# A change to a kernel

A Trainium2 kernel in Tile for eight cores. Each change is traced through the code before it is run; then its result is given, and at the end why.

## The inputs

From the reference program:

~~~python
D_MODEL = 1024
BATCH = 1
SEQ = 1024
DEPTH = 2
N_MIXERS = 2
NORM_EPS = 1e-5
DILATED_GROUPS = ((128, 1), (512, 4), (2048, 16))
N_GROUPS = len(DILATED_GROUPS)
ATTN_HEADS = 8
HEAD_DIM = D_MODEL // ATTN_HEADS
ATTN_WIDTH = ATTN_HEADS * HEAD_DIM
ATTN_IN = N_GROUPS * 3 * ATTN_WIDTH
ATTN_BLOCK = 128
ROPE_THETA = 10000.0
GLA_HEADS = 4
GLA_KEY_DIM = D_MODEL // 2
GLA_VAL_DIM = D_MODEL
GLA_DK = GLA_KEY_DIM // GLA_HEADS
GLA_DV = GLA_VAL_DIM // GLA_HEADS
GLA_GATE_RANK = 16
GLA_GATE_NORMALIZER = 16.0
GLA_CHUNK = 64
GLA_IN = 2 * GLA_KEY_DIM + 2 * GLA_VAL_DIM + GLA_GATE_RANK
D_FF = 4 * D_MODEL
kernel_name = "hybrid_dilated_attn_gla_sqrelu"
_drawn_inputs = setup_float32
def setup_float32(seed: int = 0) -> dict:
    key = jax.random.key(0)
    ks = jax.random.split(key, 16)
    n_attn = (DEPTH + 1) // N_MIXERS
    n_gla = DEPTH // N_MIXERS
    def w(k, shape, fan_in):
        return jax.random.normal(k, shape, jnp.float32) * (fan_in ** -0.5)
    def gain(k, shape):
        return 1.0 + 0.02 * jax.random.normal(k, shape, jnp.float32)
    return {
        "x": jax.random.normal(ks[0], (BATCH, SEQ, D_MODEL), jnp.float32),
        "norm_mix_w": gain(ks[1], (DEPTH, D_MODEL)),
        "norm_mlp_w": gain(ks[2], (DEPTH, D_MODEL)),
        "final_norm_w": gain(ks[3], (D_MODEL,)),
        "attn_w_in": w(ks[4], (n_attn, D_MODEL, ATTN_IN), D_MODEL),
        "attn_w_out": w(ks[5], (n_attn, ATTN_WIDTH, D_MODEL), ATTN_WIDTH),
        "gla_w_in": w(ks[6], (n_gla, D_MODEL, GLA_IN), D_MODEL),
        "gla_w_gate_up": w(ks[7], (n_gla, GLA_GATE_RANK, GLA_KEY_DIM), GLA_GATE_RANK),
        "gla_b_gate": 0.02 * jax.random.normal(ks[8], (n_gla, GLA_KEY_DIM), jnp.float32),
        "gla_norm_w": gain(ks[9], (n_gla, GLA_DV)),
        "gla_w_out": w(ks[10], (n_gla, GLA_VAL_DIM, D_MODEL), GLA_VAL_DIM),
        "mlp_w_up": w(ks[11], (DEPTH, D_MODEL, D_FF), D_MODEL),
        "mlp_w_down": w(ks[12], (DEPTH, D_FF, D_MODEL), D_FF),
    }
def setup_float32(seed=0):
    import zlib
    import numpy as np
    out = dict(_drawn_inputs(seed))
    spreads = {}
    factors = {'norm_mix_w': 2.924,
     'final_norm_w': 9.054,
     'gla_b_gate': 8.0,
     'gla_norm_w': 20.291,
     'norm_mlp_w': 2.728}
    for name, (base, spread) in spreads.items():
        noise = np.random.default_rng([zlib.crc32(name.encode()), seed]).standard_normal(out[name].shape)
        drawn = base * np.exp(spread * noise) if base else spread * noise
        out[name] = __import__('jax').numpy.asarray(drawn.astype(out[name].dtype))
    for name, factor in factors.items():
        out[name] = (out[name] * factor).astype(out[name].dtype)
    return out
def setup_inputs():
    return {k: jnp.asarray(v).astype(jnp.bfloat16) for k, v in setup_float32(0).items()}
~~~

## The kernel

This version passes the check below. Parts that the changes do not touch are left out, as marked.

~~~python
import numpy as np
import ml_dtypes
import concourse.bass as bass
from concourse import mybir
from concourse.libnrt import CoreAddress, get_dma_mask_from_physical
from concourse.replica_groups import logical_to_physical_core_id
BF = mybir.dt.bfloat16
F32 = mybir.dt.float32
F16 = mybir.dt.float16
U16 = mybir.dt.uint16
ACTF = mybir.ActivationFunctionType
ALU = mybir.AluOpType
AX = mybir.AxisListType
NEG = -1e30
EPS = 1e-5
NCORES = 8
def input_shard_spec():
    return {}
def _const_table():
    p = np.arange(128)[:, None]
    f = np.arange(128)[None, :]
    cols = {}
    parts = []
    off = 0
    def put(name, a):
        nonlocal off
        cols[name] = (off, a.shape[1])
        parts.append(a.astype(np.float32))
        off += a.shape[1]
    put("ones", np.ones((128, 128)))
    put("mneg", np.full((128, 128), -1.0 / 128))
    cur = np.where(f <= p, 0.0, NEG)
    prev = np.where(f >= p, 0.0, NEG)
    dead = np.full((128, 128), NEG)
    put("mq", np.concatenate([dead, cur, prev, cur, prev, cur], 1))
    same = (p % 2 == f % 2)
    put("mq2", np.where(same & (f <= p), 0.0, NEG))
    curT = np.where(p <= f, 0.0, NEG)
    prevT = np.where(p >= f, 0.0, NEG)
    put("mt", np.concatenate([curT, prevT, curT, prevT], 1))
    put("mt2", np.where(same & (p <= f), 0.0, NEG))
    pos = np.arange(1024, dtype=np.float32)
    inv = (np.float32(10000.0) ** (-np.arange(0, 128, 2, dtype=np.float32) / 128)).astype(np.float32)
    ang = pos[None, :] * inv[:, None]
    cos, sin = np.cos(ang), np.sin(ang)
    rope = np.concatenate([(p == f).astype(np.float32), np.concatenate([cos, cos], 0), np.concatenate([sin, -sin], 0)], 1).astype(np.float16)
    g = 1.0 / 16
    mbh = np.where((f >= 64) & (p >= 64) & (p <= f), g, 0.0) - np.where((f < 64) & (p > f) & (p < 64), g, 0.0)
    put("mbh", mbh)
    put("mend", np.where(p > f, g, 0.0))
    put("mcol", np.concatenate([np.where(p[:, :1] < 64, g, 0.0), np.full((128, 1), g)], 1))
    put("tri", np.where(p <= f, 1.0, 0.0))
    table = np.concatenate(parts, 1).astype(ml_dtypes.bfloat16)
    return table, cols, rope
def win(ap, dims, off=0):
    return bass.AP(tensor=ap.tensor, offset=ap.offset + off, ap=[list(ap.ap[0])] + [list(d) for d in dims])
def kernel(tc, ins, outs):
    nc = tc.nc
    PE, V, A, G, S = nc.tensor, nc.vector, nc.scalar, nc.gpsimd, nc.sync
    pid = nc.partition_id()
    table_np, cols, rope_np = _const_table()
    table = nc.inline_tensor(table_np, name="ctab")
    rtab = nc.inline_tensor(rope_np, name="ropetab")
    W = table_np.shape[1]
    x_d = ins["x"][0]
    out_d = outs[0][0]
    win_d = ins["attn_w_in"][0].rearrange("(k p) (c h d) -> p k c h d", p=128, c=9, h=8)
    A.preload_act_table_set("natural_log_exp_and_others")
    from contextlib import ExitStack
    with ExitStack() as st:
        const = st.enter_context(tc.sbuf_pool(name="const", bufs=1))
        ring = st.enter_context(tc.sbuf_pool(name="ring", bufs=13))
        glb = st.enter_context(tc.sbuf_pool(name="glb", bufs=1))
        acc = st.enter_context(tc.psum_pool(name="acc", bufs=4))
        wk = st.enter_context(tc.psum_pool(name="wk", bufs=4))
        def bank(pool=wk, dt=F32, name="bk"):
            return pool.tile([128, 512 if dt == F32 else 1024], dt, name=name, tag=pool.name if hasattr(pool, "name") else "b")
        def accb(dt=F32):
            return acc.tile([128, 512 if dt == F32 else 1024], dt, name="accb", tag="accb")
        def wkb(dt=F32):
            return wk.tile([128, 512 if dt == F32 else 1024], dt, name="wkb", tag="wkb")
        ct = const.tile([128, W], BF, name="ct")
        def C(name, a=0, b=None):
            o, n = cols[name]
            return ct[:, o + a:o + (n if b is None else b)]
        ct16 = const.tile([128, 128 + 2048], F16, name="ct16")
        ident16, cos_t, sin_t = ct16[:, 0:128], ct16[:, 128:1152], ct16[:, 1152:2176]
        identb = const.tile([128, 128], BF, name="identb")
        ident = identb[:]
        dmas = []
        gated = []
        sent = [None]
        GATED = 29
        pieces = []
        def slot(shape, dt=BF):
            return ring.tile(shape, dt, name="wp", tag="wp")
        def after(late_, first, why):
            tc.add_manual_dep(late_.ins, first.ins.name, mybir.DependencyInfo(mybir.DependencyClass.Sync, mybir.DependencyReason.DATA), reason=why)
        def stream(src, shape):
            t = slot(shape)
            d = S.dma_start(out=t[:], in_=src)
            if len(dmas) >= 2:
                after(d, dmas[-2], "few loads in flight")
            dmas.append(d)
            if len(dmas) == GATED + 1:
                gated.append(d)
            return t
        plan = []
        def rows_piece(w, i):
            return w.rearrange("(q k p) n -> q p k n", k=4, p=128)[i], [128, 4, 1024]
        def cols_piece(w, a):
            return w.rearrange("(k p) n -> p k n", p=128)[:, :, a:a + 512], [128, 8, 512]
# ... lines 113 to 128 left out
        def load_next():
            nonlocal plan_pos
            nm, i, src, shape = plan[plan_pos]
            got[nm, i] = stream(src, shape)
            plan_pos += 1
        attn_stack = ExitStack()
        ap_ = attn_stack.enter_context(tc.sbuf_pool(name="attn", bufs=1))
        rot = attn_stack.enter_context(tc.sbuf_pool(name="rot", bufs=3))
        xs = [slot([128, 4, 1024]) for _ in range(2)]
        xt = [xs[i // 4][:, i % 4, :] for i in range(8)]
        ws = [slot([128, 4, 8, 128]) for _ in range(2)]
        hslots = [slot([128, 4, 1024], F16) for _ in range(2)]
        order = [(2, 0), (2, 1), (1, 0), (1, 1), (0, 0), (0, 1), (2, 2), (1, 2), (0, 2)]
        wq = {gc: (ws[i // 4][:, i % 4, :, :] if i < 8 else ap_.tile([128, 8, 128], BF, name="wlast")[:]) for i, gc in enumerate(order)}
        nrow = const.tile([128, 128], BF, name="nrow")
        V.memset(nrow[:], 0.0)
        def load_x(i):
            S.dma_start(out=xt[i], in_=x_d[i * 128:(i + 1) * 128, :])
        def load_w(i):
            g, c = order[i]
            S.dma_start(out=wq[g, c], in_=win_d[:, :, g * 3 + c, bass.ds(pid, 1), :].rearrange("p k o d -> p k (o d)"))
        load_x(0)
        A.dma_start(out=ident16, in_=rtab[:, 0:128])
        A.dma_start(out=nrow[0:16, :], in_=ins["norm_mix_w"][:, :].rearrange("l (k p) -> (l k) p", p=128))
        A.dma_start(out=nrow[16:32, :], in_=ins["norm_mlp_w"][:, :].rearrange("l (k p) -> (l k) p", p=128))
        for i in range(1, 4):
            load_x(i)
        load_w(0)
        for i in range(4, 6):
            load_x(i)
        load_w(1)
        for i in range(6, 8):
            load_x(i)
        S.dma_start(out=ct16[:, 128:2176], in_=rtab[:, 128:2176])
        load_w(2)
        S.dma_start(out=ct[:], in_=table[:, :])
        for i in range(3, 9):
            load_w(i)
        V.tensor_copy(identb[:], ident16)
        xo = glb.tile([128, 1024], BF, name="xo")
        S.dma_start(out=xo[:], in_=x_d[bass.ds(pid * 128, 128), :])
        wlr = const.tile([128, 8, 128], BF, name="wlr")
        G.memset(wlr[:], 0.0)
        S.dma_start(out=wlr[:, :, 0:16], in_=ins["gla_w_in"][0].rearrange("(k p) n -> p k n", p=128)[:, :, 3072:3088])
        wup = const.tile([128, 512], BF, name="wup")
        G.memset(wup[:], 0.0)
        S.dma_start(out=wup[0:16, :], in_=ins["gla_w_gate_up"][0])
        bgb = const.tile([128, 512], BF, name="bgb")
        S.dma_start(out=bgb[:], in_=ins["gla_b_gate"][0:1, :].broadcast_to([128, 512]))
        gnb = const.tile([128, 256], BF, name="gnb")
        S.dma_start(out=gnb[:], in_=ins["gla_norm_w"][0:1, :].broadcast_to([128, 256]))
        fnb = const.tile([128, 1024], BF, name="fnb")
        S.dma_start(out=fnb[:], in_=ins["final_norm_w"][:].unsqueeze(0).broadcast_to([128, 1024]))
        ncol_ps = wkb(BF)
        PE.transpose(ncol_ps[:, 0:128], nrow[:], ident)
        ncol = const.tile([128, 32], BF, name="ncol")
        V.tensor_copy(ncol[:], ncol_ps[:, 0:32])
        epst = const.tile([128, 1], F32, name="epst")
        V.memset(epst[:], EPS)
        def rsqrt(out, ss, n):
            A.activation(out, ss, ACTF.Ln, scale=1.0 / n, bias=epst[:])
            A.activation(out, out, ACTF.Exp, scale=-0.5)
        ss0 = rot.tile([128, 8], F32, name="ss0", bufs=1)
        r0 = rot.tile([128, 8], F32, name="r0", bufs=1)
        xns, tps = {}, {}
        def squares(i):
            sq = rot.tile([128, 1024], BF, name="sq", bufs=1)
            A.activation(sq[:], xt[i], ACTF.Square, accum_out=ss0[:, i:i + 1])
        def roots(i):
            rsqrt(r0[:, i:i + 2], ss0[:, i:i + 2], 1024)
        def scale(i):
            xns[i] = rot.tile([128, 1024], F16, name="xn", bufs=4)
            (G if i % 2 else V).tensor_scalar(xns[i][:], xt[i], r0[:, i:i + 1], None, ALU.mult)
        def flip(i):
            tps[i] = wkb(F16)
            for k in range(8):
                PE.transpose(tps[i][:, k * 128:(k + 1) * 128], xns[i][:, k * 128:(k + 1) * 128], ident16)
        def place(i):
            for q in range(2):
                V.tensor_tensor(hslots[q][:, :, i * 128:(i + 1) * 128], tps[i][:, 512 * q:512 * q + 512].rearrange("p (k t) -> p k t", k=4),
                                ncol[:, 4 * q:4 * q + 4].unsqueeze(2).broadcast_to([128, 4, 128]), ALU.mult)
        hT = [hslots[k // 4][:, k % 4, :] for k in range(8)]
        qk = {}
        vt = {}
        def project_qk(g, c):
            t = ap_.tile([128, 1024], F16, name=f"qk{g}{c}")
            qk[g, c] = t
            for n in range(2):
                if g == 2:
                    ps = early[c, n]
                else:
                    ps = wkb()
                    for k in range(8):
                        PE.matmul(ps[:], wq[g, c][:, k, :], hT[k][:, n * 512:(n + 1) * 512], start=k == 0, stop=k == 7)
                raw = rot.tile([128, 512], F16, name="raw")
                A.copy(raw[:], ps[:])
                sl = slice(n * 512, (n + 1) * 512)
                tt = rot.tile([128, 512], F16, name="tt")
                V.tensor_tensor(tt[:], raw[:], cos_t[:, sl], ALU.mult)
                uu = rot.tile([128, 512], F16, name="uu")
                V.tensor_tensor(uu[0:64, :], raw[64:128, :], sin_t[64:128, sl], ALU.mult)
                V.tensor_tensor(uu[64:128, :], raw[0:64, :], sin_t[0:64, sl], ALU.mult)
                V.tensor_tensor(t[:, sl], tt[:], uu[:], ALU.add)
        def tok_ap(base, g, t):
            if g == 0:
                return base[:, t * 128:(t + 1) * 128]
            if g == 1:
                r, n = divmod(t, 2)
                return win(base, [[4, 128]], r + 512 * n)
            return win(base, [[8, 128]], t)
        def project_v(g):
            t = ap_.tile([128, 8, 128], F16, name=f"v{g}")
            vt[g] = t
            for h in range(2):
                ps = wkb()
                for j in range(4):
                    for k in range(8):
                        PE.matmul(ps[:, j * 128:(j + 1) * 128], tok_ap(hT[k], g, h * 4 + j), wq[g, 2][:, k, :],
                                  start=k == 0, stop=k == 7, skip_group_check=True)
                A.copy(t[:, h * 4:(h + 1) * 4, :].rearrange("p a b -> p (a b)"), ps[:])
        mcol = ap_.tile([128, 24], BF, name="mcol")
        def pass1(g):
            q, k_ = qk[g, 0][:], qk[g, 1][:]
            for b in range(2 if g == 2 else 4):
                ps = accb()
                if g == 2:
                    PE.matmul(ps[:], ident, C("mq2").unsqueeze(1).broadcast_to([128, 4, 128]), start=True, stop=False, skip_group_check=True)
                    for j in range(4):
                        t = 4 * b + j
                        PE.matmul(ps[:, j * 128:(j + 1) * 128], tok_ap(q, 2, t), tok_ap(k_, 2, t), start=False, stop=j == 3, skip_group_check=True)
                    V.tensor_reduce(mcol[:, 16 + 4 * b:20 + 4 * b], ps[:].rearrange("p (a f) -> p a f", a=4), AX.X, ALU.max)
                    continue
                first = g == 1 or b == 0
                PE.matmul(ps[:], ident, C("mq", 0, 512) if first else C("mq", 256, 768), start=True, stop=False, skip_group_check=True)
                for j in range(2):
                    t = 2 * b + j
                    lone = first and j == 0
                    qa = tok_ap(q, g, t)
                    if lone:
                        ka, oa = tok_ap(k_, g, t), ps[:, 128:256]
                    elif g == 0:
                        ka, oa = k_[:, (t - 1) * 128:(t + 1) * 128], ps[:, j * 256:(j + 1) * 256]
                    else:
                        ka, oa = win(k_, [[4, 256]], b), ps[:, 256:512]
                    PE.matmul(oa, qa, ka, start=False, stop=j == 1, skip_group_check=True)
                V.tensor_reduce(mcol[:, 8 * g + 2 * b:8 * g + 2 * b + 2], ps[:].rearrange("p (a f) -> p a f", a=2), AX.X, ALU.max)
        early = {}
        def early_proj(c, n, h):
            if h == 0:
                early[c, n] = accb()
            for k in range(8):
                PE.matmul(early[c, n][:, h * 256:(h + 1) * 256], wq[2, c][:, k, :], hT[k][:, n * 512 + h * 256:n * 512 + (h + 1) * 256],
                          start=h == 0 and k == 0, stop=h == 1 and k == 7, skip_group_check=True)
        ET = mybir.EngineType
        with tc.manual_schedule(engines={ET.PE, ET.DVE, ET.Activation}):
            for i in range(0, 8, 2):
                squares(i)
                squares(i + 1)
                roots(i)
                scale(i)
                scale(i + 1)
                flip(i)
                flip(i + 1)
                place(i)
                place(i + 1)
                if i >= 2:
                    for c in range(2):
                        early_proj(c, (i - 2) // 4, (i // 2 - 1) % 2)
            for c in range(2):
                early_proj(c, 1, 1)
        for i in range(9):
            load_next()
        for c in range(2):
            project_qk(2, c)
        pass1(2)
        for g in (1, 0):
            project_qk(g, 0)
            project_qk(g, 1)
            pass1(g)
        for g in (2, 1, 0):
            project_v(g)
        for i in range(4):
            load_next()
        mrow = ap_.tile([128, 1024], BF, name="mrow")
        for n in range(2):
            bs = []
            for g in range(3):
                ps = wkb()
                bs.append(ps)
                if g == 0:
                    for j in range(4):
                        t = 4 * n + j
                        PE.matmul(ps[:, j * 128:(j + 1) * 128], mcol[:, t:t + 1].broadcast_to([128, 128]), ident, start=j == 0, stop=j == 3, skip_group_check=True)
                elif g == 1:
                    for r in range(4):
                        PE.matmul(win(ps[:], [[4, 128]], r), mcol[:, 8 + 2 * r + n:9 + 2 * r + n].broadcast_to([128, 128]), ident, start=r == 0, stop=r == 3, skip_group_check=True)
# ... lines 325 to 328 left out
            m01 = rot.tile([128, 512], F32, name="m01", bufs=2)
# ... lines 330 to 332 left out
        SC = float(128 ** -0.5)
        num = [accb(), accb()]
        den = [accb(), accb()]
        started = [False, False]
        mr = mrow[:]
        def pv(half, out_dims, out_off, vg, pt, last=False):
            s = not started[half]
            started[half] = True
            PE.matmul(win(num[half][:], out_dims, out_off), vg, pt, start=s, stop=last, skip_group_check=True)
            PE.matmul(win(den[half][:], out_dims, out_off), C("ones"), pt, start=s, stop=last, skip_group_check=True)
        def expo(ps, n, nm):
            pt = rot.tile([128, 512], F16, name="pt")
            A.activation(pt[:, 0:n], ps[:, 0:n], ACTF.Exp, scale=SC)
            return pt
        mm = C("mneg")
        q, k_ = qk[2, 0][:], qk[2, 1][:]
        for b in range(2):
            ps = wkb()
            PE.matmul(ps[:], ident, C("mt2").unsqueeze(1).broadcast_to([128, 4, 128]), start=True, stop=False, skip_group_check=True)
            PE.matmul(ps[:], mm, win(mr, [[1, 4], [8, 128]], 4 * b), start=False, stop=False, skip_group_check=True)
            for j in range(4):
                t = 4 * b + j
                PE.matmul(ps[:, j * 128:(j + 1) * 128], tok_ap(k_, 2, t), tok_ap(q, 2, t), start=False, stop=j == 3, skip_group_check=True)
            pt = expo(ps, 512, f"p2{b}")
            for j in range(4):
                t = 4 * b + j
                for h in range(2):
                    pv(h, [[8, 64]], t, vt[2][:, t, :], pt[:, 128 * j + 64 * h:128 * j + 64 * h + 64])
        q, k_ = qk[1, 0][:], qk[1, 1][:]
        for r in range(4):
            ps = wkb()
            PE.matmul(ps[:, 0:384], ident, C("mt", 0, 384), start=True, stop=False, skip_group_check=True)
            PE.matmul(ps[:, 0:256], mm, win(mr, [[4, 256]], r), start=False, stop=False, skip_group_check=True)
            PE.matmul(ps[:, 256:384], mm, win(mr, [[4, 128]], r + 512), start=False, stop=False, skip_group_check=True)
            PE.matmul(ps[:, 0:256], tok_ap(k_, 1, 2 * r), win(q, [[4, 256]], r), start=False, stop=False, skip_group_check=True)
            PE.matmul(ps[:, 256:384], tok_ap(k_, 1, 2 * r + 1), win(q, [[4, 128]], r + 512), start=False, stop=True, skip_group_check=True)
            pt = expo(ps, 384, f"p1{r}")
            pv(0, [[4, 128]], r, vt[1][:, 2 * r, :], pt[:, 0:128])
            pv(1, [[4, 128]], r, vt[1][:, 2 * r, :], pt[:, 128:256])
            pv(1, [[4, 128]], r, vt[1][:, 2 * r + 1, :], pt[:, 256:384])
        oT = ap_.tile([128, 1024], F16, name="oT")
        def finish(h):
            ld = rot.tile([128, 512], F32, name="ld")
            A.activation(ld[:], den[h][:], ACTF.Ln)
            A.activation(ld[:], ld[:], ACTF.Exp, scale=-1.0)
            V.tensor_tensor(oT[:, h * 512:(h + 1) * 512], num[h][:], ld[:], ALU.mult)
        q, k_ = qk[0, 0][:], qk[0, 1][:]
        for b in range(4):
            ps = wkb()
            w2 = 512 if b < 3 else 384
            PE.matmul(ps[:, 0:w2], ident, C("mt", 0, w2), start=True, stop=False, skip_group_check=True)
            if b < 3:
                PE.matmul(ps[:], mm, win(mr, [[128, 2], [1, 256]], 256 * b), start=False, stop=False, skip_group_check=True)
            else:
                PE.matmul(ps[:, 0:256], mm, mr[:, 768:1024], start=False, stop=False, skip_group_check=True)
                PE.matmul(ps[:, 256:384], mm, mr[:, 896:1024], start=False, stop=False, skip_group_check=True)
            for j in range(2):
                t = 2 * b + j
                wd = 256 if t < 7 else 128
                PE.matmul(ps[:, j * 256:j * 256 + wd], tok_ap(k_, 0, t), q[:, t * 128:t * 128 + wd], start=False, stop=j == 1, skip_group_check=True)
            pt = expo(ps, w2, f"p0{b}")
            for j in range(2):
                t = 2 * b + j
                o = j * 256
                v_ = vt[0][:, t, :]
                if t == 7:
                    pv(1, [[1, 128]], 384, v_, pt[:, o:o + 128], last=True)
                elif t == 3:
                    pv(0, [[1, 128]], 384, v_, pt[:, o:o + 128], last=True)
                    pv(1, [[1, 128]], 0, v_, pt[:, o + 128:o + 256])
                else:
                    pv(t // 4, [[1, 256]], (t % 4) * 128, v_, pt[:, o:o + 256])
            if b == 1:
                finish(0)
        finish(1)
        oall = glb.tile([128, 8, 128], F16, name="oall")
        with tc.collective(replica_groups=[list(range(8))], shared_outs=[oall[:]], sems=1) as cc:
            inc = cc.remote_dma_broadcast_einops(oall[:], oT[:].rearrange("p (s t) -> p s t", s=8), remote_sem=cc.sems[0], rearrange="R p S f -> S p R f")
            cc.wait_inc(cc.sems[0], inc, acquire=[oall[:]])
        attn_stack.close()
        late = st.enter_context(tc.sbuf_pool(name="late", bufs=1, reuse_waits="tile"))
        def piece(nm, i):
            while (nm, i) not in got:
                load_next()
            return got[nm, i]
        def half(a, n):
            return a[:, n * 512:(n + 1) * 512]
        def transposed(xb, wcol, nm):
            t = late.tile([128, 8, 128], BF, name=nm, tag="hTl", bufs=2)
            tp = wkb(BF)
            for k in range(8):
                PE.transpose(tp[:, k * 128:(k + 1) * 128], xb[:, k * 128:(k + 1) * 128], ident)
            for n in range(2):
                src = tp[:, n * 512:(n + 1) * 512].rearrange("p (k t) -> p k t", k=4)
                if wcol is None:
                    V.tensor_copy(t[:, 4 * n:4 * n + 4, :], src)
                else:
                    V.tensor_tensor(t[:, 4 * n:4 * n + 4, :], src, wcol[:, 4 * n:4 * n + 4].unsqueeze(2).broadcast_to([128, 4, 128]), ALU.mult)
            return t
        def row_rstd(xs, nm):
            sq = late.tile([128, 1024], BF, name="sqj", tag="sqj")
            ss = late.tile([128, 2], F32, name=nm + "ss")
            for n in range(2):
                A.activation(half(sq, n), half(xs, n), ACTF.Square, accum_out=ss[:, n:n + 1])
            sm = late.tile([128, 1], F32, name=nm + "sm")
            V.tensor_tensor(sm[:], ss[:, 0:1], ss[:, 1:2], ALU.add)
            r = late.tile([128, 1], F32, name=nm)
            rsqrt(r[:], sm[:], 1024)
            return r
        def residual(ys, scal, xprev, nm):
            xb = late.tile([128, 1024], BF, name=nm + "b", tag="xb")
            xf = late.tile([128, 1024], F32, name=nm + "f", tag="xf", bufs=2)
            for dst in (xb, xf):
                for n in range(2):
                    if scal is None:
                        V.tensor_tensor(half(dst, n), ys[n][:], half(xprev, n), ALU.add)
                    else:
                        V.scalar_tensor_tensor(half(dst, n), ys[n][:], scal[:], half(xprev, n), ALU.mult, ALU.add)
            return xb, xf
        def mlp(l, xb, xf, wcol):
            r = row_rstd(xb, f"mr{l}")
            r2 = late.tile([128, 1], F32, name=f"mr2{l}")
# ... lines 455 to 457 left out
            aT = late.tile([128, 32, 128], BF, name=f"aT{l}", tag="aT")
            def down(i, ns=(0, 1)):
                w = piece(f"dn{l}", i)
                for kk in range(4):
                    kf = 4 * i + kk
                    for n in ns:
                        PE.matmul(ys[n][:], aT[:, kf, :], w[:, kk, n * 512:(n + 1) * 512], start=kf == 0, stop=kf == 31)
            for i in range(8):
# ... lines 466 to 470 left out
                z = rel.tile([128, 512], F32, name="z")
# ... lines 472 to 480 left out
            return residual(ys, r2, xf, f"mx{l}")
        rel = st.enter_context(tc.sbuf_pool(name="rel", bufs=2, reuse_waits="tile"))
        ys = [accb(), accb()]
        for h in range(8):
# ... lines 485 to 494 left out
        lrT = late.tile([128, 128], BF, name="lrT")
# ... lines 496 to 498 left out
        z = late.tile([128, 512], F32, name="zg", tag="zg")
        V.scalar_tensor_tensor(z[:], gk_ps[:], gr[:], bgb[:], ALU.mult, ALU.add)
        za = late.tile([128, 512], F32, name="za", tag="za")
# ... lines 502 to 504 left out
        ls = late.tile([128, 512], F16, name="ls")
        V.scalar_tensor_tensor(ls[:], z[:], 0.0, za[:], ALU.min, ALU.subtract)
        def proj(nm, a):
            w = piece(nm, a)
            ps = wkb()
            for k in range(8):
                PE.matmul(ps[:], gT[:, k, :], w[:, k, :], start=k == 0, stop=k == 7)
            return ps
        ET_ = {ET.DVE, ET.Activation}
        with tc.manual_schedule(engines=ET_):
# ... lines 515 to 517 left out
            ebe = late.tile([128, 512], F32, name="ebe")
# ... lines 519 to 522 left out
            ecol = late.tile([128, 4, 2], F32, name="ecol")
            A.activation(ecol[:], col_ps[:, 0:8].rearrange("p (h c) -> p h c", c=2), ACTF.Exp)
            kC = late.tile([128, 512], BF, name="kC")
            V.scalar_tensor_tensor(kC[:], k_ps[:], gr[:], ebe[:], ALU.mult, ALU.mult)
            umine = glb.tile([128, 8, 130], BF, name="umine")
# ... lines 528 to 531 left out
            v = late.tile([128, 1024], F16, name="gv")
# ... lines 533 to 541 left out
            uin = late.tile([128, 8, 130], BF, name="uin")
# ... lines 543 to 547 left out
            eb = late.tile([128, 512], F32, name="eb")
            A.activation(eb[:], bh_ps[:], ACTF.Exp)
            enb = late.tile([128, 512], F32, name="enb")
            A.activation(enb[:], bh_ps[:], ACTF.Exp, scale=-1.0)
            kh = late.tile([128, 512], BF, name="kh")
            V.scalar_tensor_tensor(kh[:], k_ps[:], gr[:], enb[:], ALU.mult, ALU.mult)
            grq = late.tile([128, 1], F32, name="grq")
            V.tensor_scalar(grq[:], gr[:], SC, None, ALU.mult)
            q_ps = proj("q", 0)
            qh = late.tile([128, 512], BF, name="qh")
# ... lines 558 to 563 left out
            khT = late.tile([128, 512], BF, name="khT")
            V.tensor_copy(khT[:], tp[:, 0:512])
            qhT = late.tile([128, 512], BF, name="qhT")
            A.copy(qhT[:], tp[:, 512:1024])
            dsum = late.tile([128, 8], F32, name="dsum")
            V.tensor_tensor(dsum[:], uin[:, :, 128], uin[:, :, 129], ALU.add)
            sout = glb.tile([128, 8, 128], BF, name="sout")
            V.memset(sout[:, 0, :], 0.0)
            sfull = late.tile([128, 6, 128], F32, name="sfull")
# ... lines 573 to 576 left out
            sin = late.tile([128, 1024], BF, name="sin")
            with tc.collective(replica_groups=[list(range(8))], shared_outs=[sin[:]], sems=1) as cc:
                inc = cc.remote_dma_broadcast_einops(sin[:].rearrange("p (r f) -> p r f", r=8), sout[:], remote_sem=cc.sems[0], rearrange="R p S f -> S p R f")
                cc.wait_inc(cc.sems[0], inc, acquire=[sin[:]])
            qw = late.tile([128, 512], BF, name="qw")
            for h in range(4):
# ... lines 583 to 586 left out
            aTm = late.tile([128, 4, 128], BF, name="aTm")
# ... lines 588 to 592 left out
            gate = late.tile([128, 1024], BF, name="gate")
            for n in range(2):
                ps = proj("g", 2048 + 512 * n)
                zz = late.tile([128, 512], F32, name="zz", tag="zg")
                V.tensor_scalar(zz[:], ps[:], gr[:], -80.0, ALU.mult, ALU.max)
                sg = late.tile([128, 512], F32, name="sg", tag="za")
# ... lines 599 to 606 left out
        og = late.tile([128, 1024], BF, name="og")
        for n in range(2):
            sso = late.tile([128, 2], F32, name=f"sso{n}")
            for j in range(2):
                sj = rel.tile([128, 256], BF, name="sj")
                A.activation(sj[:], o_ps[n][:, j * 256:(j + 1) * 256], ACTF.Square, accum_out=sso[:, j:j + 1])
            ro = late.tile([128, 2], F32, name=f"ro{n}")
# ... lines 614 to 627 left out
        NP = 4
        CW = 1024 // NP
        fin = late.tile([128, NP, 7, CW], BF, name="fin")
# ... lines 631 to 633 left out
        x4 = late.tile([128, 1024], F32, name="x4", tag="xf", bufs=2)
        x4w = [late.tile([128, 512], F32, name="x4w", tag=t) for t in ("zg", "za")]
        ss = late.tile([128, 2], F32, name="frss")
        for n in range(2):
            V.scalar_tensor_tensor(half(x4, n), ys[n][:], r2[:], half(x3f, n), ALU.mult, ALU.add)
            sq = late.tile([128, 512], BF, name="sqf", tag="sqj")
            A.activation(sq[:], half(x4, n), ACTF.Square, accum_out=ss[:, n:n + 1])
            V.tensor_tensor(x4w[n][:], half(x4, n), half(fnb, n), ALU.mult)
        sm = late.tile([128, 1], F32, name="frsm")
        V.tensor_tensor(sm[:], ss[:, 0:1], ss[:, 1:2], ALU.add)
        fr = late.tile([128, 1], F32, name="fr")
        rsqrt(fr[:], sm[:], 1024)
        mine = glb.tile([128, NP, CW], BF, name="mine")
# ... lines 647 to 671 left out
        S.dma_start(out=out_d[0:128, :], in_=mine[:].rearrange("p c d -> p (c d)"))
# ... lines 673 to 675 left out
~~~

## The check

Each version is built for the chip and then run in the instruction-level simulator with its race detector on. The run must end, and the outputs must be finite and agree with the reference within bounds. A version can fail by a data race, a semaphore race, a deadlock, NaN or inf, wrong values, a read of memory that it has not written, or a refusal by the build. The simulator fills memory that was never written with NaN and refuses most reads of bytes that still belong to an earlier tile. Tile gives a tile its slot at its first write; tiles of one tag take their slots in the order in which the code first writes them, while other ready work may be reordered; a deadlock over slots is found when the kernel is built.

## Change 1, to the kernel above

~~~diff
--- before.py
+++ after.py
@@ -28,7 +28,6 @@
         parts.append(a.astype(np.float32))
         off += a.shape[1]
     put("ones", np.ones((128, 128)))
-    put("mneg", np.full((128, 128), -1.0 / 128))
     cur = np.where(f <= p, 0.0, NEG)
     prev = np.where(f >= p, 0.0, NEG)
     dead = np.full((128, 128), NEG)
@@ -38,12 +37,12 @@
     curT = np.where(p <= f, 0.0, NEG)
     prevT = np.where(p >= f, 0.0, NEG)
     put("mt", np.concatenate([curT, prevT, curT, prevT], 1))
-    put("mt2", np.where(same & (p <= f), 0.0, NEG))
+    put("mt2", np.tile(np.where(same & (p <= f), 0.0, NEG), (1, 4)))
     pos = np.arange(1024, dtype=np.float32)
     inv = (np.float32(10000.0) ** (-np.arange(0, 128, 2, dtype=np.float32) / 128)).astype(np.float32)
     ang = pos[None, :] * inv[:, None]
     cos, sin = np.cos(ang), np.sin(ang)
-    rope = np.concatenate([(p == f).astype(np.float32), np.concatenate([cos, cos], 0), np.concatenate([sin, -sin], 0)], 1).astype(np.float16)
+    rope = np.concatenate([np.concatenate([cos, cos], 0), np.concatenate([sin, -sin], 0)], 1).astype(np.float16)
     g = 1.0 / 16
     mbh = np.where((f >= 64) & (p >= 64) & (p <= f), g, 0.0) - np.where((f < 64) & (p > f) & (p < 64), g, 0.0)
     put("mbh", mbh)
@@ -61,6 +60,7 @@
     table_np, cols, rope_np = _const_table()
     table = nc.inline_tensor(table_np, name="ctab")
     rtab = nc.inline_tensor(rope_np, name="ropetab")
+    itab = nc.inline_tensor(np.eye(128).astype(ml_dtypes.bfloat16), name="identtab")
     W = table_np.shape[1]
     x_d = ins["x"][0]
     out_d = outs[0][0]
@@ -83,8 +83,8 @@
         def C(name, a=0, b=None):
             o, n = cols[name]
             return ct[:, o + a:o + (n if b is None else b)]
-        ct16 = const.tile([128, 128 + 2048], F16, name="ct16")
-        ident16, cos_t, sin_t = ct16[:, 0:128], ct16[:, 128:1152], ct16[:, 1152:2176]
+        ct16 = const.tile([128, 2048], F16, name="ct16")
+        cos_t, sin_t = ct16[:, 0:1024], ct16[:, 1024:2048]
         identb = const.tile([128, 128], BF, name="identb")
         ident = identb[:]
         dmas = []
@@ -136,35 +136,45 @@
         rot = attn_stack.enter_context(tc.sbuf_pool(name="rot", bufs=3))
         xs = [slot([128, 4, 1024]) for _ in range(2)]
         xt = [xs[i // 4][:, i % 4, :] for i in range(8)]
-        ws = [slot([128, 4, 8, 128]) for _ in range(2)]
-        hslots = [slot([128, 4, 1024], F16) for _ in range(2)]
+        ws = [slot([128, 4, 8, 128], F16) for _ in range(2)]
+        hslots = [slot([128, 4, 1024]) for _ in range(2)]
         order = [(2, 0), (2, 1), (1, 0), (1, 1), (0, 0), (0, 1), (2, 2), (1, 2), (0, 2)]
-        wq = {gc: (ws[i // 4][:, i % 4, :, :] if i < 8 else ap_.tile([128, 8, 128], BF, name="wlast")[:]) for i, gc in enumerate(order)}
+        wq = {gc: (ws[i // 4][:, i % 4, :, :] if i < 8 else ap_.tile([128, 8, 128], F16, name="wlast")[:]) for i, gc in enumerate(order)}
+        wraw = {}
         nrow = const.tile([128, 128], BF, name="nrow")
         V.memset(nrow[:], 0.0)
         def load_x(i):
             S.dma_start(out=xt[i], in_=x_d[i * 128:(i + 1) * 128, :])
         def load_w(i):
             g, c = order[i]
-            S.dma_start(out=wq[g, c], in_=win_d[:, :, g * 3 + c, bass.ds(pid, 1), :].rearrange("p k o d -> p k (o d)"))
+            wraw[g, c] = rot.tile([128, 8, 128], BF, name="wraw", bufs=4)
+            S.dma_start(out=wraw[g, c][:], in_=win_d[:, :, g * 3 + c, bass.ds(pid, 1), :].rearrange("p k o d -> p k (o d)"))
+        def weigh(i, eng):
+            eng.tensor_tensor(wq[order[i]], wraw[order[i]][:], ncol[:, 0:8].unsqueeze(2).broadcast_to([128, 8, 128]), ALU.mult)
         load_x(0)
-        A.dma_start(out=ident16, in_=rtab[:, 0:128])
+        A.dma_start(out=identb[:], in_=itab[:, :])
         A.dma_start(out=nrow[0:16, :], in_=ins["norm_mix_w"][:, :].rearrange("l (k p) -> (l k) p", p=128))
         A.dma_start(out=nrow[16:32, :], in_=ins["norm_mlp_w"][:, :].rearrange("l (k p) -> (l k) p", p=128))
-        for i in range(1, 4):
+        load_x(1)
+        load_w(0)
+        load_x(2)
+        load_x(3)
+        load_w(1)
+        for i in range(4, 8):
             load_x(i)
-        load_w(0)
-        for i in range(4, 6):
-            load_x(i)
-        load_w(1)
-        for i in range(6, 8):
-            load_x(i)
-        S.dma_start(out=ct16[:, 128:2176], in_=rtab[:, 128:2176])
+        S.dma_start(out=ct16[:], in_=rtab[:, :])
         load_w(2)
         S.dma_start(out=ct[:], in_=table[:, :])
-        for i in range(3, 9):
-            load_w(i)
-        V.tensor_copy(identb[:], ident16)
+        load_w(3)
+        ncol_ps = wkb(BF)
+        PE.transpose(ncol_ps[:, 0:128], nrow[:], ident)
+        ncol = const.tile([128, 32], BF, name="ncol")
+        V.tensor_copy(ncol[:], ncol_ps[:, 0:32])
+        epst = const.tile([128, 1], F32, name="epst")
+        V.memset(epst[:], EPS)
+        def rsqrt(out, ss, n):
+            A.activation(out, ss, ACTF.Ln, scale=1.0 / n, bias=epst[:])
+            A.activation(out, out, ACTF.Exp, scale=-0.5)
         xo = glb.tile([128, 1024], BF, name="xo")
         S.dma_start(out=xo[:], in_=x_d[bass.ds(pid * 128, 128), :])
         wlr = const.tile([128, 8, 128], BF, name="wlr")
@@ -179,37 +189,25 @@
         S.dma_start(out=gnb[:], in_=ins["gla_norm_w"][0:1, :].broadcast_to([128, 256]))
         fnb = const.tile([128, 1024], BF, name="fnb")
         S.dma_start(out=fnb[:], in_=ins["final_norm_w"][:].unsqueeze(0).broadcast_to([128, 1024]))
-        ncol_ps = wkb(BF)
-        PE.transpose(ncol_ps[:, 0:128], nrow[:], ident)
-        ncol = const.tile([128, 32], BF, name="ncol")
-        V.tensor_copy(ncol[:], ncol_ps[:, 0:32])
-        epst = const.tile([128, 1], F32, name="epst")
-        V.memset(epst[:], EPS)
-        def rsqrt(out, ss, n):
-            A.activation(out, ss, ACTF.Ln, scale=1.0 / n, bias=epst[:])
-            A.activation(out, out, ACTF.Exp, scale=-0.5)
         ss0 = rot.tile([128, 8], F32, name="ss0", bufs=1)
         r0 = rot.tile([128, 8], F32, name="r0", bufs=1)
-        xns, tps = {}, {}
+        tps = {}
         def squares(i):
             sq = rot.tile([128, 1024], BF, name="sq", bufs=1)
             A.activation(sq[:], xt[i], ACTF.Square, accum_out=ss0[:, i:i + 1])
         def roots(i):
             rsqrt(r0[:, i:i + 2], ss0[:, i:i + 2], 1024)
-        def scale(i):
-            xns[i] = rot.tile([128, 1024], F16, name="xn", bufs=4)
-            (G if i % 2 else V).tensor_scalar(xns[i][:], xt[i], r0[:, i:i + 1], None, ALU.mult)
         def flip(i):
-            tps[i] = wkb(F16)
+            tps[i] = wkb(BF)
             for k in range(8):
-                PE.transpose(tps[i][:, k * 128:(k + 1) * 128], xns[i][:, k * 128:(k + 1) * 128], ident16)
+                PE.transpose(tps[i][:, k * 128:(k + 1) * 128], xt[i][:, k * 128:(k + 1) * 128], ident)
         def place(i):
             for q in range(2):
-                V.tensor_tensor(hslots[q][:, :, i * 128:(i + 1) * 128], tps[i][:, 512 * q:512 * q + 512].rearrange("p (k t) -> p k t", k=4),
-                                ncol[:, 4 * q:4 * q + 4].unsqueeze(2).broadcast_to([128, 4, 128]), ALU.mult)
+                V.tensor_copy(hslots[q][:, :, i * 128:(i + 1) * 128], tps[i][:, 512 * q:512 * q + 512].rearrange("p (k t) -> p k t", k=4))
         hT = [hslots[k // 4][:, k % 4, :] for k in range(8)]
         qk = {}
         vt = {}
+        rcol = {0: r0}
         def project_qk(g, c):
             t = ap_.tile([128, 1024], F16, name=f"qk{g}{c}")
             qk[g, c] = t
@@ -221,7 +219,7 @@
                     for k in range(8):
                         PE.matmul(ps[:], wq[g, c][:, k, :], hT[k][:, n * 512:(n + 1) * 512], start=k == 0, stop=k == 7)
                 raw = rot.tile([128, 512], F16, name="raw")
-                A.copy(raw[:], ps[:])
+                A.activation(raw[:], ps[:], ACTF.Copy, scale=1.0 / 64)
                 sl = slice(n * 512, (n + 1) * 512)
                 tt = rot.tile([128, 512], F16, name="tt")
                 V.tensor_tensor(tt[:], raw[:], cos_t[:, sl], ALU.mult)
@@ -236,6 +234,17 @@
                 r, n = divmod(t, 2)
                 return win(base, [[4, 128]], r + 512 * n)
             return win(base, [[8, 128]], t)
+        def norm_columns():
+            one = const.tile([1, 1], F32, name="one")
+            V.memset(one[:], 1.0 / 64)
+            ps = wkb()
+            for g in (1, 2):
+                for t in range(8):
+                    i = 8 * (g - 1) + t
+                    PE.matmul(ps[:, i:i + 1], tok_ap(rline[:], g, t), one[:], start=i == 0, stop=i == 15, skip_group_check=True)
+            for g in (1, 2):
+                rcol[g] = ap_.tile([128, 8], F32, name=f"rcol{g}")
+                V.tensor_copy(rcol[g][:], ps[:, 8 * (g - 1):8 * g])
         def project_v(g):
             t = ap_.tile([128, 8, 128], F16, name=f"v{g}")
             vt[g] = t
@@ -245,7 +254,8 @@
                     for k in range(8):
                         PE.matmul(ps[:, j * 128:(j + 1) * 128], tok_ap(hT[k], g, h * 4 + j), wq[g, 2][:, k, :],
                                   start=k == 0, stop=k == 7, skip_group_check=True)
-                A.copy(t[:, h * 4:(h + 1) * 4, :].rearrange("p a b -> p (a b)"), ps[:])
+                V.tensor_tensor(t[:, h * 4:(h + 1) * 4, :], ps[:].rearrange("p (a b) -> p a b", a=4),
+                                rcol[g][:, h * 4:(h + 1) * 4].unsqueeze(2).broadcast_to([128, 4, 128]), ALU.mult)
         mcol = ap_.tile([128, 24], BF, name="mcol")
         def pass1(g):
             q, k_ = qk[g, 0][:], qk[g, 1][:]
@@ -282,20 +292,45 @@
         ET = mybir.EngineType
         with tc.manual_schedule(engines={ET.PE, ET.DVE, ET.Activation}):
             for i in range(0, 8, 2):
-                squares(i)
-                squares(i + 1)
+                for j in (i, i + 1):
+                    squares(j)
+                    flip(j)
+                    place(j)
                 roots(i)
-                scale(i)
-                scale(i + 1)
-                flip(i)
-                flip(i + 1)
-                place(i)
-                place(i + 1)
-                if i >= 2:
-                    for c in range(2):
-                        early_proj(c, (i - 2) // 4, (i // 2 - 1) % 2)
+                if i == 0:
+                    weigh(0, V)
+                if i == 2:
+                    weigh(1, V)
+                    early_proj(0, 0, 0)
+                    early_proj(0, 0, 1)
+                if i == 4:
+                    early_proj(1, 0, 0)
+                    early_proj(1, 0, 1)
             for c in range(2):
+                early_proj(c, 1, 0)
                 early_proj(c, 1, 1)
+        r64 = rot.tile([128, 8], F32, name="r64", bufs=1)
+        rhi = rot.tile([128, 8], BF, name="rhi", bufs=1)
+        rlo = rot.tile([128, 8], BF, name="rlo", bufs=1)
+        rline = ap_.tile([1, 1024], F32, name="rline")
+        for n in range(2):
+            c4 = slice(4 * n, 4 * n + 4)
+            V.tensor_scalar(r64[:, c4], r0[:, c4], 64.0, None, ALU.mult)
+            V.tensor_copy(rhi[:, c4], r64[:, c4])
+            V.tensor_tensor(rlo[:, c4], r64[:, c4], rhi[:, c4], ALU.subtract)
+            ps = wkb()
+            for j in range(4):
+                i = 4 * n + j
+                for k, part in enumerate((rhi, rlo)):
+                    PE.matmul(ps[:, j * 128:(j + 1) * 128], part[:, i:i + 1].broadcast_to([128, 128]), ident, start=j == 0 and k == 0, stop=j == 3 and k == 1, skip_group_check=True)
+            for tab in (cos_t, sin_t):
+                V.tensor_tensor(tab[:, n * 512:(n + 1) * 512], ps[:], tab[:, n * 512:(n + 1) * 512], ALU.mult)
+            A.copy(rline[:, n * 512:(n + 1) * 512], ps[0:1, :])
+        weigh(2, G)
+        for i in range(4, 9):
+            load_w(i)
+            weigh(i - 1, G)
+        weigh(8, G)
         for i in range(9):
             load_next()
         for c in range(2):
@@ -305,6 +340,7 @@
             project_qk(g, 0)
             project_qk(g, 1)
             pass1(g)
+        norm_columns()
         for g in (2, 1, 0):
             project_v(g)
         for i in range(4):
@@ -344,12 +380,17 @@
             pt = rot.tile([128, 512], F16, name="pt")
             A.activation(pt[:, 0:n], ps[:, 0:n], ACTF.Exp, scale=SC)
             return pt
-        mm = C("mneg")
+        def joined(mask, maxes):
+            t = rot.tile([128, 512], BF, name="joined", bufs=4)
+            for o, w, src in maxes:
+                V.tensor_tensor(t[:, o:o + w] if len(src.shape) == 2 else t[:, o:o + w].rearrange("p (a b) -> p a b", a=src.shape[1]),
+                                mask[:, o:o + w] if len(src.shape) == 2 else mask[:, o:o + w].rearrange("p (a b) -> p a b", a=src.shape[1]), src, ALU.subtract)
+            return t
         q, k_ = qk[2, 0][:], qk[2, 1][:]
         for b in range(2):
             ps = wkb()
-            PE.matmul(ps[:], ident, C("mt2").unsqueeze(1).broadcast_to([128, 4, 128]), start=True, stop=False, skip_group_check=True)
-            PE.matmul(ps[:], mm, win(mr, [[1, 4], [8, 128]], 4 * b), start=False, stop=False, skip_group_check=True)
+            jt = joined(C("mt2"), [(0, 512, win(mr, [[1, 4], [8, 128]], 4 * b))])
+            PE.matmul(ps[:], ident, jt[:], start=True, stop=False, skip_group_check=True)
             for j in range(4):
                 t = 4 * b + j
                 PE.matmul(ps[:, j * 128:(j + 1) * 128], tok_ap(k_, 2, t), tok_ap(q, 2, t), start=False, stop=j == 3, skip_group_check=True)
@@ -361,9 +402,8 @@
         q, k_ = qk[1, 0][:], qk[1, 1][:]
         for r in range(4):
             ps = wkb()
-            PE.matmul(ps[:, 0:384], ident, C("mt", 0, 384), start=True, stop=False, skip_group_check=True)
-            PE.matmul(ps[:, 0:256], mm, win(mr, [[4, 256]], r), start=False, stop=False, skip_group_check=True)
-            PE.matmul(ps[:, 256:384], mm, win(mr, [[4, 128]], r + 512), start=False, stop=False, skip_group_check=True)
+            jt = joined(C("mt"), [(0, 256, win(mr, [[4, 256]], r)), (256, 128, win(mr, [[4, 128]], r + 512))])
+            PE.matmul(ps[:, 0:384], ident, jt[:, 0:384], start=True, stop=False, skip_group_check=True)
             PE.matmul(ps[:, 0:256], tok_ap(k_, 1, 2 * r), win(q, [[4, 256]], r), start=False, stop=False, skip_group_check=True)
             PE.matmul(ps[:, 256:384], tok_ap(k_, 1, 2 * r + 1), win(q, [[4, 128]], r + 512), start=False, stop=True, skip_group_check=True)
             pt = expo(ps, 384, f"p1{r}")
@@ -371,21 +411,22 @@
             pv(1, [[4, 128]], r, vt[1][:, 2 * r, :], pt[:, 128:256])
             pv(1, [[4, 128]], r, vt[1][:, 2 * r + 1, :], pt[:, 256:384])
         oT = ap_.tile([128, 1024], F16, name="oT")
-        def finish(h):
-            ld = rot.tile([128, 512], F32, name="ld")
-            A.activation(ld[:], den[h][:], ACTF.Ln)
+        def finish(q):
+            h, o = q // 2, (q % 2) * 256
+            ld = rot.tile([128, 256], F32, name="ld")
+            A.activation(ld[:], den[h][:, o:o + 256], ACTF.Ln)
             A.activation(ld[:], ld[:], ACTF.Exp, scale=-1.0)
-            V.tensor_tensor(oT[:, h * 512:(h + 1) * 512], num[h][:], ld[:], ALU.mult)
+            V.tensor_tensor(oT[:, q * 256:(q + 1) * 256], num[h][:, o:o + 256], ld[:], ALU.mult)
         q, k_ = qk[0, 0][:], qk[0, 1][:]
         for b in range(4):
             ps = wkb()
-            w2 = 512 if b < 3 else 384
-            PE.matmul(ps[:, 0:w2], ident, C("mt", 0, w2), start=True, stop=False, skip_group_check=True)
             if b < 3:
-                PE.matmul(ps[:], mm, win(mr, [[128, 2], [1, 256]], 256 * b), start=False, stop=False, skip_group_check=True)
+                w2 = 512
+                jt = joined(C("mt"), [(0, 512, win(mr, [[128, 2], [1, 256]], 256 * b))])
             else:
-                PE.matmul(ps[:, 0:256], mm, mr[:, 768:1024], start=False, stop=False, skip_group_check=True)
-                PE.matmul(ps[:, 256:384], mm, mr[:, 896:1024], start=False, stop=False, skip_group_check=True)
+                w2 = 384
+                jt = joined(C("mt"), [(0, 256, mr[:, 768:1024]), (256, 128, mr[:, 896:1024])])
+            PE.matmul(ps[:, 0:w2], ident, jt[:, 0:w2], start=True, stop=False, skip_group_check=True)
             for j in range(2):
                 t = 2 * b + j
                 wd = 256 if t < 7 else 128
@@ -400,11 +441,16 @@
                 elif t == 3:
                     pv(0, [[1, 128]], 384, v_, pt[:, o:o + 128], last=True)
                     pv(1, [[1, 128]], 0, v_, pt[:, o + 128:o + 256])
+                elif t == 5:
+                    pv(1, [[1, 128]], 128, v_, pt[:, o:o + 128], last=True)
+                    pv(1, [[1, 128]], 256, v_, pt[:, o + 128:o + 256])
                 else:
                     pv(t // 4, [[1, 256]], (t % 4) * 128, v_, pt[:, o:o + 256])
             if b == 1:
                 finish(0)
-        finish(1)
+                finish(1)
+            if b >= 2:
+                finish(b)
         oall = glb.tile([128, 8, 128], F16, name="oall")
         with tc.collective(replica_groups=[list(range(8))], shared_outs=[oall[:]], sems=1) as cc:
             inc = cc.remote_dma_broadcast_einops(oall[:], oT[:].rearrange("p (s t) -> p s t", s=8), remote_sem=cc.sems[0], rearrange="R p S f -> S p R f")
~~~

### Trace

1. Hunks in order.
 - Tables: `mneg` goes, `mt2` becomes 512 wide, the identity leaves `rope`, and `itab` (bf16) is added.
 - `ct16` shrinks to 2048 columns, so `cos_t`/`sin_t` move.
 - `ws` and `wlast` become F16, `hslots` become BF. New `wraw` (rot, bufs 4), new `weigh`.
 - The load order changes, and `ncol`, `epst`, `rsqrt` move up.
 - `scale`/`xn` go. `flip` transposes raw `xt`, `place` only copies.
 - `project_qk` copies with scale 1/64. `norm_columns` and `rcol` are new, and `project_v` multiplies by `rcol`.
 - The manual section is reordered. Then come `r64`, `rhi`, `rlo`, `rline`, the table scaling and `weigh` on G.
 - `joined` replaces the `mneg` matmuls. `finish` works by quarters, with a split at `t == 5`.

2. Tables and columns. `rope` is now [cos|sin], 2048 columns. `S.dma_start(out=ct16[:], in_=rtab[:, :])` fills all 2048; `cos_t` is 0:1024, `sin_t` 1024:2048. `cols` offsets are recomputed by `put`. `identb` is filled by a DMA from `itab`, both [128,128] BF. The printed users of `ident16` and of `C("mneg")` are all replaced. The left-out lines are outside the change.

3. Does the moved `ncol` block read anything unwritten? `PE.transpose(ncol_ps[:, 0:128], nrow[:], ident)` reads `nrow` (memset, then two DMAs earlier in the code) and `identb` (DMA earlier). `weigh` reads `ncol` only when called, and its first call is in the manual section. Closed by that order and by the dependencies tracked from accesses.

4. `wraw` slots. Loads 0 to 3 take the four slots. `weigh(0, V)` and `weigh(1, V)` run in the manual section, then `weigh(2, G)`. Loop trip i=4: `load_w(4)` needs a freed slot, and `weigh(0)` is traced before it; then `weigh(3)`. Trip i=6: `load_w(6)` needs a freed slot, and `weigh(2)` is traced before it; then `weigh(5)`. Trip i=8: `load_w(8)` needs a freed slot again, and `weigh(4)` is traced before it, in trip 5. `weigh(8, G)` ends it. The weighs traced before each load free enough slots for it, and none of those needs a later DMA on S. No cycle.

5. Ring slots under tag `wp`, 13. The first writes are now `xs[0]`, `xs[1]`, then `hslots` by `place(0)`, `ws[0]` by `weigh(0)`, and `ws[1]` by `weigh(4, G)`: six. Nine `load_next` calls follow: seven free slots, then two released by `xs`, whose readers (`squares`, `flip`) lie in the manual section. The next four calls come after `project_v`, when `ws` and `hslots` are finished. No hold-up.

6. Manual section by hand. i=0: tokens 0 and 1 are squared, flipped and placed, then `roots(0)` and `weigh(0)`. i=2: tokens 2 and 3 are placed, `weigh(1)`, then `early_proj(0,0,0)` and `(0,0,1)` read hT columns 0:512, all placed, and `wq[2,0]`, weighed. i=4: `early_proj(1,0,·)` uses `wq[2,1]`, weighed at i=2. After i=6 columns 512:1024 exist and `early_proj(c,1,·)` follow. The accb tiles are four for four slots. `tps` takes wkb slots one at a time, and each `place` follows its `flip` in code. On DVE `weigh(0)` sits behind `place(1)`; its inputs come from a DMA and `ncol`, so nothing circles.

7. Operand types. Transposes are BF in and BF out with a BF identity. The projections pair F16 weights with BF activations; the earlier code paired BF weights with F16 activations, so both ways mix two 2-byte types. `weigh` on G touches only SBUF. `tensor_tensor` in the table scaling and in `project_v` has one PSUM input each, within the Trainium skill's PSUM page limit of one.

8. Normalisation algebra. `wq` holds w times `ncol[:, 0:8]`; columns 0:8 are layer 0's mix weights, k matching `"(k p)"`. The raw projection lacks r. `rhi + rlo` is 64·r to about 16 bits. In the broadcast matmul, output[m,f] = part[f,i], so `ps[:, j*128+f]` is 64r of token 512n+128j+f. Flags: j=0,k=0 starts and clears the bank's bits; j=0,k=1 adds; j=1,k=0 finds clear bits and overwrites; j=3,k=1 stops. This agrees with the skill's PSUM page. cos·64r is near 64, safe in F16, and `raw` carries 1/64. Both RoPE terms are of the same token, so r factors out. `project_qk` follows the table writes in code and reads `cos_t`, so it is ordered behind them.

9. Does `ACTF.Copy` honour `scale`? The skill gives ACTIVATE as func(scale·in + bias) and says multiplying by a constant runs on this engine; it also notes special Copy operand handling without detail. The formula supports the scale, with a small residue.

10. `norm_columns`. `rline` [1,1024] F32 is fully written by two `A.copy` calls from `ps[0:1, :]`. `one` is 1/64. Each matmul has lhsT [1,128] fp32 and rhs [1,1], giving column i = r of the strided tokens. g=1, t=3: divmod gives r=1, n=1, offset 513 step 4, last 1021. g=2, t=7: last 7+8·127=1023. Both stay inside. i=0 starts; the other columns overwrite on clear bits. `rcol[1]` gets columns 0:8, `rcol[2]` 8:16, in the same t order that `project_v` uses. For g=0, `r0[p, t]` is token 128t+p. `rcol[1]` and `rcol[2]` exist before `project_v`. An fp32 matmul is allowed: it loads its own weights.

11. `joined`. `mrow` has the same row on every partition, so the old -1/128 sum gave -m; the new tile is mask − m per partition and the identity passes it through. m is BF, so 0 − m is exact, and −1e30 stays. Shapes: `win(mr, [[1,4],[8,128]], 4b)` is [128,4,128] and meets a 512-wide `mt2` with a=4. g=1 writes 0:256 and 256:384 and reads 0:384. g=0, b=2 reads up to 512+128+255=895; b=3 writes and reads 384. No unwritten bytes are read.

12. Is `finish(2)` too early? Half 1 columns 0:128 take keys of tile 3 (b=1) and tile 4; columns 128:256 take tile 4's 256-wide `pv` and tile 5's first part. All lie in b ≤ 2. Tile 5's second part goes to 256:384; tiles 6 and 7 write 256:512 at b=3. `finish(0)` and `finish(1)` come after t=3. Groups 1 and 2 were added earlier to both halves.

13. Does PE write `num[1]` and `den[1]` again while ACT or DVE reads them? The same tile and bank are involved, so the dependency tracker serialises PE's b=3 writes behind the reads. Stop has no effect on data per the PSUM page; reading a partial sum under synchronisation is allowed. The matmuls carry `skip_group_check=True`, and half 0 already read columns without their own stop.

14. Space. The attention phase loses `xn` (8192) and gains `wraw` (8192), `rline` 4096 and `joined` 4096, less 3072 from `ld`. The printed tiles there sum to about 196,000 bytes of roughly 212,992. In the late phase const grows 288: `ct` 4384 to 4896 padded, `ct16` minus 256, `one` 32. Printed late tiles with ring, const and glb reach about 210,000; the left-out tiles prevent a total, and the growth is small.

15. Weighing. No fault was found on any schedule. The riskiest new access is `finish(2)` reading half of an open bank, closed by its columns' writes all lying in b ≤ 2 and by the per-bank ordering. The lesser residues are Copy with a scale, the one-partition fp32 matmul, and 288 bytes in the late phase. The forecast is a pass.

Verdict before the run: it passes the check (chance of passing: 80 in 100).

### Result

The version passed the check.

## Why change 1 passed

A near version read memory that it had not written, or went out of bounds:

~~~text
concourse.bass_interp.WorkerFailure: Worker process crashed during simulation: 1 (exit code 1), 2 (exit code 1), 3 (exit code 1), 4 (exit code 1), 5 (exit code 1), 6 (exit code 1), 8 (exit code 1)
Worker 1 raised RuntimeError: Attempt to read data for sbuf tensor r0_177 (id: 30) accessed memory that's uninitialized
(The other workers' errors are in this exception's `raised`, and on stderr.)
~~~

From that version to this one:

~~~diff
--- before.py
+++ after.py
@@ -206,21 +206,4 @@
                 V.tensor_copy(hslots[q][:, :, i * 128:(i + 1) * 128], tps[i][:, 512 * q:512 * q + 512].rearrange("p (k t) -> p k t", k=4))
         hT = [hslots[k // 4][:, k % 4, :] for k in range(8)]
-        r64 = rot.tile([128, 8], F32, name="r64", bufs=1)
-        rhi = rot.tile([128, 8], BF, name="rhi", bufs=1)
-        rlo = rot.tile([128, 8], BF, name="rlo", bufs=1)
-        rline = ap_.tile([1, 1024], F32, name="rline")
-        for n in range(2):
-            c4 = slice(4 * n, 4 * n + 4)
-            V.tensor_scalar(r64[:, c4], r0[:, c4], 64.0, None, ALU.mult)
-            V.tensor_copy(rhi[:, c4], r64[:, c4])
-            V.tensor_tensor(rlo[:, c4], r64[:, c4], rhi[:, c4], ALU.subtract)
-            ps = wkb()
-            for j in range(4):
-                i = 4 * n + j
-                for k, part in enumerate((rhi, rlo)):
-                    PE.matmul(ps[:, j * 128:(j + 1) * 128], part[:, i:i + 1].broadcast_to([128, 128]), ident, start=j == 0 and k == 0, stop=j == 3 and k == 1, skip_group_check=True)
-            for tab in (cos_t, sin_t):
-                V.tensor_tensor(tab[:, n * 512:(n + 1) * 512], ps[:], tab[:, n * 512:(n + 1) * 512], ALU.mult)
-            A.copy(rline[:, n * 512:(n + 1) * 512], ps[0:1, :])
         qk = {}
         vt = {}
@@ -327,4 +310,21 @@
                 early_proj(c, 1, 0)
                 early_proj(c, 1, 1)
+        r64 = rot.tile([128, 8], F32, name="r64", bufs=1)
+        rhi = rot.tile([128, 8], BF, name="rhi", bufs=1)
+        rlo = rot.tile([128, 8], BF, name="rlo", bufs=1)
+        rline = ap_.tile([1, 1024], F32, name="rline")
+        for n in range(2):
+            c4 = slice(4 * n, 4 * n + 4)
+            V.tensor_scalar(r64[:, c4], r0[:, c4], 64.0, None, ALU.mult)
+            V.tensor_copy(rhi[:, c4], r64[:, c4])
+            V.tensor_tensor(rlo[:, c4], r64[:, c4], rhi[:, c4], ALU.subtract)
+            ps = wkb()
+            for j in range(4):
+                i = 4 * n + j
+                for k, part in enumerate((rhi, rlo)):
+                    PE.matmul(ps[:, j * 128:(j + 1) * 128], part[:, i:i + 1].broadcast_to([128, 128]), ident, start=j == 0 and k == 0, stop=j == 3 and k == 1, skip_group_check=True)
+            for tab in (cos_t, sin_t):
+                V.tensor_tensor(tab[:, n * 512:(n + 1) * 512], ps[:], tab[:, n * 512:(n + 1) * 512], ALU.mult)
+            A.copy(rline[:, n * 512:(n + 1) * 512], ps[0:1, :])
         weigh(2, G)
         for i in range(4, 9):
~~~

The riskiest spot is where the new r chain reads `r0`. In this change `r0` is filled two columns at a time by `roots(i)`, called inside the manual section: `rsqrt(r0[:, i:i + 2], ss0[:, i:i + 2], 1024)` for i = 0, 2, 4, 6. The line `V.tensor_scalar(r64[:, c4], r0[:, c4], 64.0, None, ALU.mult)` reads columns 0:4, then 4:8. It stands after the `with tc.manual_schedule(...)` block, so all eight columns have a traced writer before the read, and the dependency can be recorded.

The near version differs only in that this block stood directly after `hT = [...]`, where `roots` was at most defined and not yet called. The first `tensor_scalar` then read `r0` with no earlier write in the code. The message names exactly that: "Attempt to read data for sbuf tensor r0_177 (id: 30) accessed memory that's uninitialized". The reading instruction is not named; the `tensor_scalar` for n=0 is the likely one.

The rule comes from the code and the message: a dependency on a tile is built from accesses already traced, so a read written before its producer waits for nothing.

The rest of the chain follows in order: `rhi`, `rlo`, the table scaling, `rline`, then `project_qk` and `norm_columns`.

On a chip. No chip run of this version is shown, and a pass in the simulator leaves that open.

The trace in hindsight. The forecast was right. Step 8 carries the scaling chain and step 6 places `roots` in the manual section, but no step closes the read of `r0` by `r64`: who fills columns 0:8 before it was never asked. Step 15 instead named `finish(2)` as the riskiest access.

Step 4's conclusion stands: each `load_w(i)` of the loop needs one more freed `wraw` slot, and the `weigh` of `wraw` number i - 4 is traced before that load, as `weigh(i - 1, G)` has it.

The pass settles the doubts over `ACTF.Copy` with a scale, the fp32 one-partition matmul and the late space, for the checker only. Step 14 rested partly on left-out tiles.

To carry over. When a change moves a derived value's computation, check that every column it reads is written by a call that runs earlier in the code, not merely by a function defined earlier.
